# A change to a kernel

A Trainium2 kernel in Tile for eight cores. Each change is traced through the code before it is run; then its result is given, and at the end why.

## The inputs

From the reference program:

~~~python
D_MODEL = 1024
BATCH = 1
SEQ = 1024
DEPTH = 2
N_A = DEPTH // 2
N_B = DEPTH - N_A
HEAD_DIM = 64
N_HEADS = D_MODEL // HEAD_DIM
N_META = 16
BLOCK = 128
PAD = BLOCK - N_META
D_DECAY_LORA = max(32, int(round(1.8 * D_MODEL ** 0.5 / 32)) * 32)
D_AAA_LORA = max(32, int(round(1.8 * D_MODEL ** 0.5 / 32)) * 32)
D_MV_LORA = max(32, int(round(1.3 * D_MODEL ** 0.5 / 32)) * 32)
D_GATE_LORA = max(32, int(round(0.6 * D_MODEL ** 0.8 / 32)) * 32)
D_FF = int(math.ceil(8 * D_MODEL / 3 / 256)) * 256
CONV_WIDTH = 3
GN_EPS = 64e-5
RMS_EPS = 1e-6
kernel_name = "yoco_rwkv7_stickbreaking_hybrid"
~~~

The reference program's inputs, by name, type and shape, before any split over the cores:

~~~text
x: bfloat16 [1, 1024, 1024]
meta_tokens: bfloat16 [16, 1024]
norm_mix_g: bfloat16 [2, 1024]
norm_ffn_g: bfloat16 [2, 1024]
ffn_up: bfloat16 [2, 1024, 5632]
ffn_conv_w: bfloat16 [2, 3, 5632]
ffn_conv_b: bfloat16 [2, 5632]
ffn_down: bfloat16 [2, 2816, 1024]
rw_mix: bfloat16 [1, 6, 1024]
rw_wr: bfloat16 [1, 1024, 1024]
rw_wk: bfloat16 [1, 1024, 1024]
rw_wv: bfloat16 [1, 1024, 1024]
rw_wo: bfloat16 [1, 1024, 1024]
rw_w0: bfloat16 [1, 1024]
rw_w1: bfloat16 [1, 1024, 64]
rw_w2: bfloat16 [1, 64, 1024]
rw_a0: bfloat16 [1, 1024]
rw_a1: bfloat16 [1, 1024, 64]
rw_a2: bfloat16 [1, 64, 1024]
rw_g1: bfloat16 [1, 1024, 160]
rw_g2: bfloat16 [1, 160, 1024]
rw_kk: bfloat16 [1, 1024]
rw_ka: bfloat16 [1, 1024]
rw_rk: bfloat16 [1, 16, 64]
rw_lnx_g: bfloat16 [1, 1024]
rw_lnx_b: bfloat16 [1, 1024]
rw_v0: bfloat16 [0, 1024]
rw_v1: bfloat16 [0, 1024, 32]
rw_v2: bfloat16 [0, 32, 1024]
kv_norm_g: bfloat16 [1024]
sb_wk: bfloat16 [1024, 1024]
sb_wv: bfloat16 [1024, 1024]
sb_wq: bfloat16 [1, 1024, 1024]
sb_wo: bfloat16 [1, 1024, 1024]
final_norm_g: bfloat16 [1024]
~~~

## The kernel

This version passes the check below. Parts that the changes do not touch are left out, as marked.

~~~python
from contextlib import ExitStack
import numpy as np
import concourse.bass as bass
from concourse import mybir
from concourse.kernels.custom_comms.mesh import tile_mesh_alltoall_device
from concourse.libnrt import PhysicalAddress, get_dma_mask_from_physical, logical_to_physical_core_id
AF = mybir.ActivationFunctionType
OP = mybir.AluOpType
BF = mybir.dt.bfloat16
HF = mybir.dt.float16
F32 = mybir.dt.float32
G8 = [list(range(8))]
L, D, NM, T, NC_ = 1040, 1024, 16, 130, 8
E0 = T + 4
E1 = T + 2
FF, F2 = 2816, 5632
C = 64
NCH = 17
LP = NCH * C
NPAIR = 9
LN2 = float(np.log(2.0))
GN_EPS, RMS_EPS = 64e-5, 1e-6
def input_shard_spec():
    ax = ("core_a", "core_b", "hbm")
    return {
        "rw_kk": (None, ax),
        "rw_ka": (None, ax),
        "rw_rk": (None, ax, None),
        "rw_lnx_g": (None, ax),
        "rw_lnx_b": (None, ax),
    }
# ... lines 32 to 35 left out
    ident = (p == c).astype(np.float32)
# ... lines 37 to 50 left out
def kernel(tc, ins, outs):
    nc = tc.nc
    V, A, P, PE = nc.vector, nc.scalar, nc.gpsimd, nc.tensor
# ... lines 54 to 56 left out
    def evac(out, in_):
        flip[0] ^= 1
        if flip[0]:
            A.copy(out, in_)
        else:
            V.tensor_copy(out, in_)
# ... lines 63 to 66 left out
    with cpool as cp, wpool as wp:
        def slab_rows(w2d, k0, n=4, gate=None, gate_fn=None):
            t = wp.tile([128, 4, 1024], BF, name="slab", tag="slab")
            if gate is not None:
                (gate_fn or P.tensor_copy)(t[0:1, 0, 0:1], gate)
            nc.sync.dma_start(out=t[:, 0:n, :], in_=w2d[k0 * 128:(k0 + n) * 128, :].rearrange("(k p) n -> p k n", p=128))
            return t
        def slab_cols(w2d, c0, gate=None):
            t = wp.tile([128, 8, 512], BF, name="slabc", tag="slab")
            if gate is not None:
                P.tensor_copy(t[0:1, 0, 0:1], gate)
            nc.sync.dma_start(out=t[:], in_=w2d[:, c0:c0 + 512].rearrange("(k p) n -> p k n", p=128))
            return t
        def two(w2d, gate=None, gate_fn=None):
            return [slab_rows(w2d, 0, gate=gate, gate_fn=gate_fn), slab_rows(w2d, 4)]
        def ksl(slabs, kt, m):
            return slabs[kt // 4][:, kt % 4, m * 128:(m + 1) * 128]
        cst = cp.tile([128, cnp.shape[1]], HF, name="cst")
        A.dma_start(out=cst[:, 0:128], in_=cdram[:, 0:128])
        A.preload_act_table_set("natural_log_exp_and_others")
        def cc(name):
            o, n = coff[name]
            return cst[:, o:o + n]
        ident = cc("ident")
        identb = cp.tile([128, 128], BF, name="identb")
        V.tensor_copy(identb[:], ident)
        ones = cp.tile([128, 128], BF, name="ones")
        V.memset(ones[:], 1.0)
        mb = cp.tile([128, E0], BF, name="mb")
        V.memset(mb[:], 1.0)
        V.memset(mb[:, 0:2], 0.0)
        epsr = cp.tile([128, 1], F32, name="epsr")
        V.memset(epsr[:], RMS_EPS)
        epsg = cp.tile([128, 1], F32, name="epsg")
        V.memset(epsg[:], GN_EPS)
        bkk = cp.tile([128, 1], F32, name="bkk")
        V.memset(bkk[:], 10.0 * LN2)
        H = cp.tile([128, 8, E0], F32, name="H")
        VT = cp.tile([128, 112], F32, name="VT")
        CV = [cp.tile([128, 4, 44], F32, name=f"CV{i}") for i in range(2)]
        YG = cp.tile([128, 4 + LP], HF, name="YG")
# ... lines 108 to 110 left out
        rcv = {}
        for nme in "kvrg":
            rcv[nme] = rp.tile([128, LP], HF, name=f"r_{nme}")
            P.memset(rcv[nme][:, L:LP], 0.0)
        rwa = rp.tile([128, 2, LP], HF, name="r_wa")
# ... lines 116 to 118 left out
        AR = p1.tile([128, 2, LP], BF, name="AR")
        ARc = AR[:].rearrange("p a (c s) -> p a c s", s=C)
        PP = p1.tile([128, NCH, C + 1], F32, name="PP")
        aF = p1.tile([128, NCH, C], HF, name="aF")
        bt = p1.tile([128, NCH, C], BF, name="bt")
        kt = p1.tile([128, NCH, C], BF, name="kt")
        bh = p1.tile([128, NCH, C], HF, name="bh")
        kh = p1.tile([128, NCH, C], HF, name="kh")
        bvb = p1.tile([128, LP], HF, name="bvb")
        SS = p1.tile([128, NCH + 1, C], HF, name="SS")
# ... lines 129 to 133 left out
        ET = mybir.EngineType
        with tc.sbuf_pool(name="p0", bufs=1) as sp, tc.psum_pool(name="q0", bufs=8) as pp, tc.manual_schedule(engines={ET.PE, ET.Activation, ET.DVE, ET.SP}):
            def bank(dt=F32):
                return pp.tile([128, 512 if dt is F32 else 1024], dt, name="bk", tag="bk")
            xa = sp.tile([128, 1024], BF, name="xa")
            xm = sp.tile([22, 1024], BF, name="xm")
            offx = nc.s_assert_within(pid * T - 20 * s1, 0, 890, skip_runtime_bounds_check_because="core 0 starts at 0, core 7 at 890")
            xin = ins["x"][0]
            vA = sp.tile([64, 128], BF, name="vA")
            vB = p1.tile([32, 128], BF, name="vB")
            vC = sp.tile([5, 128], BF, name="vC")
# ... lines 145 to 149 left out
            w1t = sp.tile([128, 8, 64], BF, name="w1t")
            a1t = sp.tile([128, 8, 64], BF, name="a1t")
            g1t = sp.tile([128, 8, 160], BF, name="g1t")
            w2t = sp.tile([65, 1024], BF, name="w2t")
            a2t = sp.tile([65, 1024], BF, name="a2t")
# ... lines 155 to 160 left out
            def vec(t, nm, r0, n):
                nc.sync.dma_start(out=t[r0:r0 + n, :], in_=ins[nm][:].flatten().rearrange("(r p) -> r p", p=128))
# ... lines 163 to 175 left out
            vt = sp.tile([128, 64], F32, name="vt")
            vtb = sp.tile([128, 64], BF, name="vtb")
# ... lines 178 to 180 left out
            sq = sp.tile([128, 1024], BF, name="sq")
            ss = sp.tile([128, 2], F32, name="ss")
            V.memset(ss[:], 1.0)
            A.activation(sq[:], xa[:], AF.Square, accum_out=ss[:, 0:1])
            nm_ = sp.tile([22, 1024], HF, name="nm_")
            V.scalar_tensor_tensor(nm_[:], xm[:], 1.0, xm[:], OP.mult, OP.mult, accum_out=ss[0:22, 1:2])
            rs = sp.tile([128, 2], F32, name="rs")
            A.activation(rs[:], ss[:], AF.Ln, scale=1.0 / D, bias=epsr[:])
            A.activation(rs[:], rs[:], AF.Exp, scale=-0.5)
            na = sp.tile([128, 1024], HF, name="na")
            V.tensor_scalar(na[:], xa[:], rs[:, 0:1], None, OP.mult)
            V.tensor_scalar(nm_[:], xm[:], rs[0:22, 1:2], None, OP.mult)
            def vb(i, n, k=8):
                return vtb[:, i:i + k].unsqueeze(2).to_broadcast([128, k, n])
            xpn = sp.tile([128, 8, 154], HF, name="xpn")
            V.memset(xpn[:, :, 0:4], 0.0)
            b2 = bank(HF)
            for k in range(8):
                PE.transpose(b2[:, k * 22:(k + 1) * 22], nm_[:, k * 128:(k + 1) * 128], ident[0:22, 0:22])
            for q in range(2):
                b = bank(HF)
                for k in range(4 * q, 4 * q + 4):
                    PE.transpose(b[:, (k % 4) * 128:(k % 4 + 1) * 128], na[:, k * 128:(k + 1) * 128], ident)
                if q == 0:
                    V.tensor_tensor(xpn[:, 0:4, 20:148], b[:, 0:512].rearrange("p (k t) -> p k t", k=4), vb(0, 128, 4), OP.mult)
# ... lines 206 to 212 left out
            xpr = sp.tile([128, 8, 154], BF, name="xpr")
# ... lines 214 to 218 left out
            for k in range(8):
                PE.transpose(br[:, k * 22:(k + 1) * 22], xm[:, k * 128:(k + 1) * 128], identb[0:22, 0:22])
            A.copy(xpr[:, :, 20:148], b[:].rearrange("p (k t) -> p k t", k=8))
            r2v = br[:, 0:176].rearrange("p (k t) -> p k t", k=8)
            A.copy(xpr[:, :, 148:154], r2v[:, :, 0:6])
            A.copy(xpr[:, :, 4:20], r2v[:, :, 6:22])
            P.tensor_copy(H[:], xpr[:, :, bass.ds(off, E0)])
            ng = sp.tile([128, 8, T], HF, name="ng")
            dx = sp.tile([128, 8, T], HF, name="dx")
            V.tensor_copy(ng[:], xpn[:, :, bass.ds(off + 4, T)])
            V.tensor_tensor(dx[:], xpn[:, :, bass.ds(off + 3, T)], ng[:], OP.subtract)
            def mix_tile():
                return sp.tile([128, 8, T], HF, name="mx", tag="mx", bufs=4)
            def mixed_v(i):
                m = mix_tile()
                for k in range(8):
                    V.scalar_tensor_tensor(m[:, k, :], dx[:, k, :], vt[:, 16 + 8 * i + k:17 + 8 * i + k], ng[:, k, :], OP.mult, OP.add)
                return m
            def mixed_a(i):
                m = mix_tile()
                for k in range(8):
                    A.activation(m[:, k, :], dx[:, k, :], AF.Copy, scale=vt[:, 16 + 8 * i + k:17 + 8 * i + k])
                V.tensor_tensor(m[:], m[:], ng[:], OP.add)
                return m
            def mixed_p(i):
                m = mix_tile()
                P.tensor_tensor(m[:], dx[:], vb(16 + 8 * i, T), OP.mult)
                P.tensor_tensor(m[:], m[:], ng[:], OP.add)
                return m
            sndt = [wp.tile([128, 4096], HF, name="slabh", tag="slab") for _ in range(2)]
            snd = {}
            swa = sndt[0][:, 0:16 * T].rearrange("p (a k t) -> p a k t", k=8, a=2)
            for i, nme in enumerate("krvg"):
                o = 16 * T if i == 0 else (i - 1) * 8 * T
                snd[nme] = sndt[1 if i else 0][:, o:o + 8 * T].rearrange("p (k t) -> p k t", k=8)
            def a2a(nme):
                tile_mesh_alltoall_device(tc, by8(rcv[nme]), snd[nme], replica_groups=G8)
            xr = mixed_p(0)
            xw = mixed_v(1)
# ... lines 258 to 264 left out
            tw = sp.tile([65, T], HF, name="tw")
            ta = sp.tile([65, T], HF, name="ta")
            V.memset(tw[64:65, :], 1.0)
            V.memset(ta[64:65, :], 1.0)
            A.activation(tw[0:64, :], b[0:64, 0:T], AF.Tanh)
            A.copy(ta[0:64, :], b2[0:64, 0:T])
            xk = mixed_v(2)
            for ia, (nme, w2, tt, sc) in enumerate((("w", w2t, tw, -0.5 * float(np.exp(-0.5))), ("a", a2t, ta, -0.5))):
                tmp = sp.tile([128, 8, T], F32, name="tmp", bufs=2)
                for g in range(3):
                    m0, n = 3 * g, min(3, 8 - 3 * g)
                    b = bank()
                    for j in range(n):
                        PE.matmul(b[:, j * T:(j + 1) * T], w2[:, (m0 + j) * 128:(m0 + j + 1) * 128], tt[:], start=True, stop=True)
                    A.activation(tmp[:, m0:m0 + n, :], b[:, 0:n * T].rearrange("p (m t) -> p m t", m=n), AF.Tanh, scale=0.5)
                V.tensor_scalar(swa[:, ia], tmp[:], sc, sc, OP.mult, OP.add)
            tile_mesh_alltoall_device(tc, rwa[:, :, 0:L].rearrange("p a (r t) -> p a r t", r=8), swa, "R P a S F -> S P a R F", replica_groups=G8)
            xg = mixed_a(5)
            def proj(dst, slabs, src, g0=0, g1=3):
                for g in range(g0, g1):
                    m0, n = 3 * g, min(3, 8 - 3 * g)
                    b = bank()
                    for j in range(n):
                        for k in range(8):
                            PE.matmul(b[:, j * T:(j + 1) * T], ksl(slabs, k, m0 + j), src[:, k, :], start=(k == 0), stop=(k == 7))
                    A.copy(dst[:, m0:m0 + n, :], b[:, 0:n * T].rearrange("p (m t) -> p m t", m=n))
            proj(snd["k"], wk, xk)
            a2a("k")
            xv = mixed_v(3)
            b = bank(BF)
# ... lines 295 to 303 left out
            gs = wp.tile([128, 4096], BF, name="slabg", tag="slab")
            g2a, g2b = gs[:, 0:1024], gs[0:32, 1024:2048]
            cvr = gs[0:88, 2048:2560].rearrange("p (l a t) -> p l a t", l=2, a=2)
            tg1 = p1.tile([128, T], HF, name="tg1")
            tg2 = p1.tile([32, T], HF, name="tg2")
            A.activation(tg1[:], b[:, 0:T], AF.Tanh, scale=0.5)
            A.activation(tg2[:], b2[0:32, 0:T], AF.Tanh, scale=0.5)
            wv = [slab_rows(ins["rw_wv"][0], 0, gate=tg2[0:1, 0:1], gate_fn=A.copy)]
            V.tensor_scalar(tg1[:], tg1[:], 0.5, 0.5, OP.mult, OP.add)
            V.tensor_scalar(tg2[:], tg2[:], 0.5, 0.5, OP.mult, OP.add)
            A.preload_act_table_set("natural_log_exp_and_others")
            proj(snd["r"], wr, xr, 0, 2)
            ksq = bt
            A.activation(fl(ksq), rcv["k"][:], AF.Square, scale=kkv)
            proj(snd["r"], wr, xr, 2, 3)
            a2a("r")
            wv.append(slab_rows(ins["rw_wv"][0], 4, gate=snd["r"][0:1, 7, 0:1], gate_fn=A.copy))
            nc.sync.dma_start(out=g2a, in_=ins["rw_g2"][0, 0:128, :])
            nc.sync.dma_start(out=g2b, in_=ins["rw_g2"][0, 128:160, :])
            for nm, r0, n in (("norm_ffn_g", 0, 16), ("kv_norm_g", 16, 8), ("final_norm_g", 24, 8)):
                vec(vB, nm, r0, n)
            for l in range(2):
                nc.sync.dma_start(out=cvr[:, l, 0, :], in_=ins["ffn_conv_w"][l, 0:2, :].flatten().rearrange("(r p) -> r p", p=128))
                nc.sync.dma_start(out=cvr[0:44, l, 1, :], in_=ins["ffn_conv_w"][l, 2, :].rearrange("(r p) -> r p", p=128))
                nc.sync.dma_start(out=cvr[44:88, l, 1, :], in_=ins["ffn_conv_b"][l, :].rearrange("(r p) -> r p", p=128))
            cum = wp.tile([128, 2048], F32, name="slabf", tag="slab")[:, 0:LP]
            Pinv = wp.tile([128, 2048], F32, name="slabf", tag="slab")[:, 0:LP].rearrange("p (c s) -> p c s", s=C)
            rn = wp.tile([128, 2048], F32, name="slabf", tag="slab")[:, 0:LP]
            hb = wp.tile([128, 4096], HF, name="slabh", tag="slab")
# ... lines 333 to 339 left out
            k2 = wp.tile([128, 4096], HF, name="slabh", tag="slab")[:, 0:LP].rearrange("p (c s) -> p c s", s=C)
            k2f = k2.rearrange("p c s -> p (c s)")
            kam = sp.tile([128, 2], F32, name="kam")
# ... lines 343 to 346 left out
            V.memset(k2[:, L // C, L % C:], 0.0)
            V.tensor_tensor(by8(k2f), by8(rcv["k"]), by8(fl(t1)), OP.mult)
            for o, n in pieces:
                b = bank()
                PE.matmul(b[:, 0:n], cc("bones"), fl(ksq)[:, o:o + n], start=True, stop=True)
                V.tensor_scalar(rn[:, o:o + n], b[:, 0:n], 1e-24, float(2.0 ** 20), OP.max, OP.mult)
            for sl in (slice(0, 512), slice(512, LP)):
                A.activation(rn[:, sl], rn[:, sl], AF.Ln)
                A.activation(rn[:, sl], rn[:, sl], AF.Exp, scale=-0.5, bias=bkk[:])
            def keys1(lo, hi):
                V.scalar_tensor_tensor(kknf[:, lo:hi], rcv["k"][:, lo:hi], kkv, rn[:, lo:hi], OP.mult, OP.mult)
                hl = min(hi, L)
                V.tensor_tensor(nbf[:, lo:hl], kknf[:, lo:hl], rwa[:, 1, lo:hl], OP.mult)
            def keys2(lo, hi):
                c0, c1 = lo // C, hi // C
                V.tensor_tensor(aF[:, c0:c1], kkn[:, c0:c1], PP[:, c0:c1, 0:C], OP.mult)
                A.copy(ARc[:, 0, c0:c1], aF[:, c0:c1])
                V.tensor_tensor(bt[:, c0:c1], nb[:, c0:c1], Pinv[:, c0:c1], OP.mult)
                V.tensor_tensor(kt[:, c0:c1], k2[:, c0:c1], Pinv[:, c0:c1], OP.mult)
            def keys3(lo, hi):
                c0, c1 = lo // C, hi // C
                V.tensor_tensor(ARc[:, 1, c0:c1], rv["r"][:, c0:c1], PP[:, c0:c1, 1:C + 1], OP.mult)
            def keys4(lo, hi):
                c0, c1 = lo // C, hi // C
                V.tensor_tensor(bh[:, c0:c1], nb[:, c0:c1], Ph[:, c0:c1], OP.mult)
                V.tensor_tensor(kh[:, c0:c1], k2[:, c0:c1], Ph[:, c0:c1], OP.mult)
# ... lines 373 to 377 left out
            for kh_ in range(2):
                for g in range(3):
                    m0, n = 3 * g, min(3, 8 - 3 * g)
                    for j in range(n):
                        for k in range(4 * kh_, 4 * kh_ + 4):
                            PE.matmul(bvs[g][:, j * T:(j + 1) * T], ksl(wv, k, m0 + j), xv[:, k, :], start=(k == 0 and j == 0), stop=(k == 7), skip_group_check=True)
                    if kh_:
                        A.copy(snd["v"][:, m0:m0 + n, :], bvs[g][:, 0:n * T].rearrange("p (m t) -> p m t", m=n))
            a2a("v")
            brk = p1.tile([128, 128], HF, name="brk")
            mones = p1.tile([128, 128], HF, name="mones")
            cen = p1.tile([128, 128], HF, name="cen")
            gl = p1.tile([128, LP], HF, name="gl")
            bog = p1.tile([128, LP], HF, name="bog")
            V.tensor_scalar(brk[:], cc("bones"), rkv, None, OP.mult)
            V.tensor_scalar(mones[:], cc("bones"), 1.0 / 64, None, OP.mult)
            V.scalar_tensor_tensor(cen[:], cc("bones"), -1.0 / 64, ident, OP.mult, OP.add)
            def prep():
                keys1(512, LP)
                keys4(0, 512)
                yield
                keys2(512, LP)
                yield
                keys3(512, LP)
                keys4(512, LP)
                V.tensor_tensor(ch(bvb), rv["r"], k2, OP.mult)
                yield
                for g in range(3):
                    m0, n = 3 * g, min(3, 8 - 3 * g)
                    b = b1()
                    for j in range(n):
                        PE.matmul(b[:, j * T:(j + 1) * T], g2a[:, (m0 + j) * 128:(m0 + j + 1) * 128], tg1[:], start=True, stop=False)
                        PE.matmul(b[:, j * T:(j + 1) * T], g2b[:, (m0 + j) * 128:(m0 + j + 1) * 128], tg2[:], start=False, stop=True)
                    A.copy(snd["g"][:, m0:m0 + n, :], b[:, 0:n * T].rearrange("p (m t) -> p m t", m=n))
                    yield
                a2a("g")
                for l in range(2):
                    b = b1(BF)
                    PE.transpose(b[:, 0:88], cvr[:, l, 0, :], identb[0:88, 0:88])
                    PE.transpose(b[:, 88:176], cvr[:, l, 1, :], identb[0:88, 0:88])
                    if l == 0:
                        PE.transpose(b[:, 256:288], vB[:], identb[0:32, 0:32])
                        V.tensor_copy(VT[:, 16:48], b[:, 256:288])
                    A.copy(CV[l][:], b[:, 0:176].rearrange("p (a m) -> p a m", a=4))
                    yield
                yield
                yield
                P.tensor_scalar(gl[:], rcv["g"][:], lgv, None, OP.mult)
            wo0 = two(ins["rw_wo"][0], rcv["v"][0:1, 0:1], A.copy)
        with ExitStack():
            np_ = [128] * 8 + [64]
            flat = lambda t: t[:].rearrange("p c s -> p (c s)")
            btf, ktf, bhf, khf, aFf = flat(bt), flat(kt), flat(bh), flat(kh), flat(aF)
            with tc.sbuf_pool(name="p1b", bufs=5) as st, tc.psum_pool(name="q1b", bufs=8) as pp:
                def b1(dt=F32):
                    return pp.tile([128, 512 if dt is F32 else 1024], dt, name="b1", tag="b1")
                load = {"A": 0.0, "V": 0.0}
                def ev(out, in_, cols):
                    ca, cv = load["A"] + cols * 0.83 + 60, load["V"] + cols * 1.04 + 65
                    if ca <= cv:
                        load["A"] = ca
                        A.copy(out, in_)
                    else:
                        load["V"] = cv
                        V.tensor_copy(out, in_)
                def mm(out, l, r, start=False):
                    PE.matmul(out, l, r, start=start, stop=True, skip_group_check=True)
                hsl = [slice(64 * h, 64 * h + 64) for h in range(2)]
                def scan_chunk(c, QG):
                    j = c % 2
                    b = b1()
                    for h in range(2):
                        mm(b[hsl[h], 0:64], ident[hsl[h], hsl[h]], QG[hsl[h], j, 2, :], True)
                    for h in range(2):
                        mm(b[hsl[h], 0:64], QG[hsl[h], j, 0, :], SS[hsl[h], c, :])
                    V.scalar_tensor_tensor(SS[:, c + 1, :], SS[:, c, :], PP[:, c, C:C + 1], b[:, 0:64], OP.mult, OP.add)
                    load["V"] += 200
                fin = ((0, 512), (512, 384), (896, 192))
                def bonus(g):
                    o, n = fin[g]
                    bb = b1()
                    PE.matmul(bb[:, 0:n], brk[:], bvb[:, o:o + n], start=True, stop=True)
                    bo = st.tile([128, 512], HF, name="bo", bufs=1)
                    V.tensor_tensor(bo[:, 0:n], bb[:, 0:n], rcv["v"][:, o:o + n], OP.mult)
                    V.scalar_tensor_tensor(bog[:, o:o + n], bo[:, 0:n], lbv, rcv["g"][:, o:o + n], OP.add, OP.mult)
                    load["V"] += 2 * n
                    yield
                def finish(g, y):
                    o, n = fin[g]
                    yc = b1()
                    PE.matmul(yc[:, 0:n], cen[:], y[:, 0:n], start=True, stop=True)
                    y2 = st.tile([128, 512], BF, name="y2", bufs=2)
                    A.activation(y2[:, 0:n], yc[:, 0:n], AF.Square)
                    yg = st.tile([128, 512], HF, name="yg", bufs=2)
                    V.tensor_tensor(yg[:, 0:n], yc[:, 0:n], gl[:, o:o + n], OP.mult)
                    yield
                    va = b1()
                    PE.matmul(va[:, 0:n], mones[:], y2[:, 0:n], start=True, stop=True)
                    rs2 = st.tile([128, 512], F32, name="rs2", bufs=2)
                    A.activation(rs2[:, 0:n], va[:, 0:n], AF.Ln, bias=epsg[:])
                    rs3 = st.tile([128, 512], HF, name="rs3", bufs=2)
                    A.activation(rs3[:, 0:n], rs2[:, 0:n], AF.Exp, scale=-0.5)
                    yield
                    V.tensor_tensor(yg[:, 0:n], yg[:, 0:n], rs3[:, 0:n], OP.mult)
                    V.tensor_tensor(YG[:, 4 + o:4 + o + n], yg[:, 0:n], bog[:, o:o + n], OP.add)
                ys = [None] * 3
                def pair(p):
                    n = np_[p]
                    t0 = 128 * p
                    nch = n // 64
                    cd = [(c, d) for d in range(2) for c in range(nch)]
                    MK = st.tile([128, 2, 5, 64], HF, name="MK", bufs=9)
                    for d in range(2):
                        b = b1()
                        bv = b[:, 0:320].rearrange("p (a t) -> p a t", a=5)
                        for o in (0, 2, 4):
                            for c in range(nch):
                                hs = hsl[c ^ d]
                                tt = slice(t0 + 64 * c, t0 + 64 * c + 64)
                                if o < 4:
                                    mm(bv[hsl[c], o:o + 2, :], (ktf if o else btf)[hs, tt], AR[hs, :, tt], o == 0)
                                else:
                                    mm(bv[hsl[c], 4, :], AR[hs, 0, tt], btf[hs, tt])
                        V.tensor_tensor(MK[0:n, d], bv[0:n], cc("mask")[0:n].rearrange("p (a t) -> p a t", a=5), OP.mult)
                    load["V"] += 800
                    yield
                    def np_tile():
                        b = b1()
                        return b[:, 0:384].rearrange("p (h a t) -> p h a t", h=2, a=3), st.tile([128, 2, 3, 64], HF, name="NP", bufs=14)
                    bv, cur = np_tile()
                    for c, d in cd:
                        mm(bv[hsl[c], d, 0, :], MK[hsl[c], d, 0, :], MK[hsl[c], d, 4, :], d == 0)
                    for c, d in cd:
                        mm(bv[hsl[c], d, 1, :], MK[hsl[c], d, 4, :], MK[hsl[c], d, 0, :])
                    for c in range(nch):
                        mm(bv[hsl[c], :, 2, :], ident[hsl[c], hsl[c]], MK[hsl[c], :, 0, :])
                    for c in range(nch):
                        mm(bv[hsl[c], :, 2, :], ident[hsl[c], hsl[c]], cc("i64")[hsl[c]].unsqueeze(1).to_broadcast([64, 2, 64]))
                    ev(cur[0:n], bv[0:n], 384)
                    yield
                    for it in range(1, 5):
                        bv, nxt = np_tile()
                        last = it == 4
                        for c, d in cd:
                            mm(bv[hsl[c], d, 1 if last else 0, :], cur[hsl[c], d, 1, :], cur[hsl[c], d, 0, :], d == 0)
                        lo = 2 if last else 1
                        for c, d in cd:
                            mm(bv[hsl[c], d, lo:3, :], cur[hsl[c], d, 0, :], cur[hsl[c], d, lo:3, :])
                        for c in range(nch):
                            mm(bv[hsl[c], :, 2, :], ident[hsl[c], hsl[c]], cur[hsl[c], :, 2, :])
                        lo = 1 if last else 0
                        ev(nxt[0:n, :, lo:3, :], bv[0:n, :, lo:3, :], 128 * (3 - lo))
                        cur = nxt
                        yield
                    TM = st.tile([128, 4, 128], HF, name="TM", bufs=6)
                    b = b1(HF)
                    for i, src in enumerate((rcv["v"][:, t0:t0 + n], aFf[:, t0:t0 + n], bhf[:, t0:t0 + n], khf[:, t0:t0 + n])):
                        PE.transpose(b[0:n, i * 128:(i + 1) * 128], src, ident)
                    ev(TM[0:n], b[0:n, 0:512].rearrange("p (a c) -> p a c", a=4), 512)
                    b = b1()
                    bv = b[:, 0:256].rearrange("p (a h t) -> p a h t", a=2, h=2)
                    TX = st.tile([128, 2, 2, 64], HF, name="TX", bufs=6)
                    UW = st.tile([128, 2, 128], HF, name="UW", bufs=6)
                    QG = st.tile([128, 2, 4, 64], HF, name="QG", bufs=8)
                    for c, d in cd:
                        mm(bv[hsl[c], 0, d, :], cur[hsl[c], d, 1, :], cur[hsl[c], d, 2, :], d == 0)
                    for c in range(nch):
                        mm(bv[hsl[c], 0], ident[hsl[c], hsl[c]], cur[hsl[c], :, 2, :])
                    for c, d in cd:
                        mm(bv[hsl[c], 1, d, :], MK[hsl[c], d, 2, :], TM[hsl[c], 0, hsl[c ^ d]])
                    ev(TX[0:n], bv[0:n], 256)
                    yield
                    b = b1()
                    bv = b[:, 0:256].rearrange("p (h a t) -> p h a t", h=2, a=2)
                    for c, d in cd:
                        mm(bv[hsl[c], d, 0, :], TX[hsl[c], 0, d, :], TX[hsl[c], 1, d, :], d == 0)
                    for c, d in cd:
                        mm(bv[hsl[c], d, 1, :], TX[hsl[c], 0, d, :], TM[hsl[c], 1, hsl[c ^ d]])
                    ev(UW[0:n].rearrange("p h (a t) -> p h a t", a=2), bv[0:n], 256)
                    yield
                    bc = [b1() for _ in range(nch)]
                    for i in range(6):
                        if nch == 1 and i in (0, 2, 3):
                            continue
                        for d in range(2):
                            for c in range(nch):
                                hs, rs_ = hsl[c ^ d], hsl[c]
                                U, W = UW[rs_, d, 0:64], UW[rs_, d, 64:128]
                                TMi = lambda a: TM[rs_, a, hs]
                                l, r, o = ((W, TMi(2), 0), (W, MK[rs_, d, 1, :], 1), (TMi(2), U, 2), (TMi(3), TMi(0), 2), (U, MK[rs_, d, 1, :], 3), (TMi(0), MK[rs_, d, 3, :], 3))[i]
                                mm(bc[c][hs, 64 * o:64 * o + 64], l, r, i == 0 or (nch == 1 and i == 1))
                    for c in range(nch):
                        if nch == 2:
                            ev(QG[:, c].rearrange("p a t -> p (a t)"), bc[c][:, 0:256], 256)
                        else:
                            for o in (1, 3):
                                ev(QG[:, c, o, :], bc[c][:, 64 * o:64 * o + 64], 64)
                    yield
                    ready[p] = post(p, n, nch, QG)
                def post(p, n, nch, QG):
                    for c in range(2 * p, min(2 * p + nch, NCH - 1)):
                        scan_chunk(c, QG)
                        yield
                    g = 0 if p < 4 else 1 if p < 7 else 2
                    if ys[g] is None:
                        ys[g] = st.tile([128, 512], HF, name="ysb", bufs=3)
                    b = b1()
                    o = (p - (0, 4, 7)[g]) * 128
                    for j in range(nch):
                        tt = slice(128 * p + 64 * j, 128 * p + 64 * j + 64)
                        for h in range(2):
                            mm(b[hsl[h], 64 * j:64 * j + 64], SS[hsl[h], 2 * p + j, :], QG[hsl[h], j, 1, :], j == 0)
                        for h in range(2):
                            mm(b[hsl[h], 64 * j:64 * j + 64], SS[hsl[h], 2 * p + j, :], AR[hsl[h], 1, tt])
                    V.tensor_tensor(ys[g][:, o:o + n].rearrange("p (a t) -> p a t", t=64), b[:, 0:n].rearrange("p (a t) -> p a t", t=64), QG[:, 0:nch, 3, :], OP.add)
                    load["V"] += 200
                    if p in (3, 6, 8):
                        yield
                        yield from finish(g, ys[g])
                ready = {}
                order = [0, 1, 2, 3, 4, 5, 6, 7, 8]
                live, tick, done, tail = [], 0, 0, []
                while live or order or done < NPAIR or tail:
                    if order:
                        live.append(pair(order.pop(0)))
                    if tick == 0:
                        live.append(prep())
                    if tick in (11, 13, 15):
                        live.append(bonus((tick - 11) // 2))
                    tick += 1
                    for gen in list(live):
                        if next(gen, "end") == "end":
                            live.remove(gen)
                    if done in ready and len(tail) < 3:
                        tail.append(ready.pop(done))
                        done += 1
                    for gen in list(tail):
                        if next(gen, "end") == "end":
                            tail.remove(gen)
        p1stack.close()
        rstack.close()
        def a2a_tokens(sp, bank, src_ap, ne, name):
            wb = bank()
            for _ in range(9):
                PE.matmul(wb[:, 0:3 * ne], ones[:], src_ap[:, 0:3, :], start=True, stop=True)
            r = sp.tile([128, 8, ne], HF, name="rcv" + name)
            tile_mesh_alltoall_device(tc, r[:], src_ap, replica_groups=G8)
            return r
        def windows(buf, start, ne):
            a = buf[:, start:start + ne].unsqueeze(1).to_broadcast([128, 8, ne])
            return bass.AP(a.tensor, a.offset, [a.ap[0], [T, 8], [1, ne]])
        def add_proj(sp, bank, slabs, src, hv, ne):
            for g in range(3):
                m0, n = 3 * g, min(3, 8 - 3 * g)
                b = bank()
                for j in range(n):
                    for k in range(8):
                        PE.matmul(b[:, j * ne:(j + 1) * ne], ksl(slabs, k, m0 + j), src[:, k, :], start=(k == 0), stop=(k == 7))
                V.tensor_tensor(hv[:, m0:m0 + n, :], hv[:, m0:m0 + n, :], b[:, 0:n * ne].rearrange("p (m t) -> p m t", m=n), OP.add)
        def rstd(sp, bank, hv, ne, warm=0):
            b = bank()
            sq = sp.tile([128, 8, E0], BF, name="sqn")
# ... lines 640 to 644 left out
            for _ in range(warm):
                PE.matmul(wb[:, 0:3 * ne], ones[:], sq[:, 0:3, 0:ne], start=True, stop=True)
            r = sp.tile([128, E0], F32, name="rstd")
            A.activation(r[:, 0:ne], b[:, 0:ne], AF.Ln, scale=1.0 / D, bias=epsr[:])
            A.activation(r[:, 0:ne], r[:, 0:ne], AF.Exp, scale=-0.5)
            return r
        def prescaled(sp, hv, gi, ne, name):
            t = sp.tile([128, 8, ne], F32, name=name)
            for k in range(8):
                V.tensor_scalar(t[:, k, :], hv[:, k, :], VT[:, gi + k:gi + k + 1], None, OP.mult)
            return t
        def normed(out, hg, r, ne):
            for k in (0, 2, 4, 6):
                V.tensor_tensor(out[:, k:k + 2, :], hg[:, k:k + 2, :], r[:, 0:ne].unsqueeze(1).to_broadcast([128, 2, ne]), OP.mult)
        fw = {}
        def ffn_loads(lay, n0=0, n1=17, gate=None):
            up, dn = ins["ffn_up"][lay], ins["ffn_down"][lay]
            cb, dsl = fw.setdefault(lay, ({}, {}))
            for n, i in list(enumerate((0, 5, 6, "d0", 1, 7, "d1", 2, 8, "d2", 3, 9, "d3", 4, 10, "d4", "d5")))[n0:n1]:
                gt = gate if n < 10 else None
                if isinstance(i, int):
                    cb[i] = slab_cols(up, 512 * i, gt)
                else:
                    j = int(i[1])
                    dsl[j] = slab_rows(dn, 4 * j, min(4, 22 - 4 * j), gate=gt)
        def ffn(lay, hv, ne, mask, extra=None):
            no = ne - 2
# ... lines 672 to 676 left out
            with tc.sbuf_pool(name="ff", bufs=1) as sp, tc.psum_pool(name="fq", bufs=5) as pp, tc.manual_schedule(engines={mybir.EngineType.Activation}):
                def bank():
                    return pp.tile([128, 512], F32, name="bk", tag="bk")
# ... lines 680 to 684 left out
                hn = sp.tile([128, 8, ne], HF, name="hn")
                normed(hn, hg, r, ne)
                act = sp.tile([128, 22, no], HF, name="act")
                acc = [pp.tile([128, 512], F32, name=f"acc{i}", bufs=1) for i in range(3)]
# ... lines 689 to 696 left out
                def conv(m):
                    b = pre[m] if m in pre else bank()
                    for k in range(0 if m not in pre else 8, 8):
                        PE.matmul(b[:, 0:ne], cb[m // 4][:, k, (m % 4) * 128:(m % 4) * 128 + 128], hn[:, k, :], start=(k == 0), stop=(k == 7))
                    t = sp.tile([128, no], F32, name="cv", bufs=8)
                    A.activation(t[:], b[:, 2:ne], AF.Identity, scale=w[:, 2, m:m + 1], bias=w[:, 3, m:m + 1])
                    V.scalar_tensor_tensor(t[:], b[:, 1:ne - 1], w[:, 1, m:m + 1], t[:], OP.mult, OP.add)
                    V.scalar_tensor_tensor(t[:], b[:, 0:no], w[:, 0, m:m + 1], t[:], OP.mult, OP.add)
                    return t
                def gated(i, tg, tv):
                    sg = sp.tile([128, no], F32, name="sg", bufs=4)
                    A.activation(sg[:], tg[:], AF.Silu)
                    V.tensor_tensor(act[:, i, :], sg[:], tv[:], OP.mult)
                def down(i):
                    for m in range(8):
                        PE.matmul(acc[m // 3][:, (m % 3) * no:(m % 3) * no + no], dsl[i // 4][:, i % 4, m * 128:(m + 1) * 128], act[:, i, :], start=(i == 0 and m % 3 == 0), stop=(i == 21), skip_group_check=True)
                hist = []
                for i in range(22):
                    tg = conv(i)
                    tv = conv(22 + i)
                    hist.append((i, tg, tv))
                    if i >= 1:
                        gated(*hist[i - 1])
# ... lines 720 to 726 left out
                for g in range(3):
                    n = min(3, 8 - 3 * g)
                    V.tensor_tensor(ho[:, 3 * g:3 * g + n, :], ho[:, 3 * g:3 * g + n, :], acc[g][:, 0:n * no].rearrange("p (m t) -> p m t", m=n), OP.add)
            return ho
        with tc.sbuf_pool(name="w0", bufs=1) as sp, tc.psum_pool(name="w0q", bufs=4) as pp:
            bank = lambda: pp.tile([128, 512], F32, name="bk", tag="bk")
            yr = a2a_tokens(sp, bank, windows(YG, 0, E0), E0, "y")
            add_proj(sp, bank, wo0, yr, H, E0)
        rstack = ExitStack()
        rp = rstack.enter_context(tc.sbuf_pool(name="rcv1", bufs=1))
        rkq = rp.tile([128, 2, L], HF, name="r1_kq")
        rcv = {"v": rp.tile([128, L], HF, name="r1_v"), "k": rkq[:, 0, :], "q": rkq[:, 1, :]}
        OG = rp.tile([128, 2 + L], HF, name="OG")
# ... lines 740 to 743 left out
        def load_qkv():
            for n, w in (("k", ins["sb_wk"]), ("q", ins["sb_wq"][0]), ("v", ins["sb_wv"])):
                wsb[n] = []
                for i in range(2):
                    t = wp2.tile([128, 4, 1024], BF, name=f"w2_{n}{i}")
                    P.tensor_copy(t[0:1, 0, 0:1], H[0:1, 7, 0:1])
                    nc.sync.dma_start(out=t[:], in_=w[i * 512:(i + 1) * 512, :].rearrange("(k p) n -> p k n", p=128))
                    wsb[n].append(t)
        h2 = ffn(0, H, E0, None, load_qkv)
        wo1 = two(ins["sb_wo"][0])
        with tc.sbuf_pool(name="qk", bufs=1) as sp, tc.psum_pool(name="qkp", bufs=4) as pp, tc.manual_schedule(engines={mybir.EngineType.Activation}):
            bank = lambda: pp.tile([128, 512], F32, name="bk", tag="bk")
# ... lines 756 to 760 left out
            skq = sp.tile([128, 2, 8, T], HF, name="skq")
            xkv = sp.tile([128, 8, T], HF, name="xkv")
            xq = sp.tile([128, 8, T], HF, name="xq")
            normed(xkv, hgk, r, T)
            normed(xq, hgq, r, T)
            for nme, src in (("k", xkv), ("q", xq), ("v", xkv)):
                dst = sp.tile([128, 8, T], HF, name="s1v") if nme == "v" else skq[:, "kq".index(nme)]
                for g in range(3):
                    m0, n = 3 * g, min(3, 8 - 3 * g)
                    b = bank()
                    for j in range(n):
                        for k in range(8):
                            PE.matmul(b[:, j * T:(j + 1) * T], ksl(wsb[nme], k, m0 + j), src[:, k, :], start=(k == 0), stop=(k == 7))
                    bv = b[:, 0:n * T].rearrange("p (m t) -> p m t", m=n)
                    if nme == "q":
                        A.mul(dst[:, m0:m0 + n, :], bv, 0.125)
                    else:
                        evac(dst[:, m0:m0 + n, :], bv)
                if nme == "q":
                    tile_mesh_alltoall_device(tc, rkq[:].rearrange("p a (r t) -> p a r t", r=8), skq[:], "R P a S F -> S P a R F", replica_groups=G8)
                elif nme == "v":
                    tile_mesh_alltoall_device(tc, rcv["v"][:].rearrange("p (r t) -> p r t", r=8), dst[:], replica_groups=G8)
        wstack.close()
        ffn_loads(1, 0, 17, rcv["v"][0:1, 0:1])
        groups = [(0, 384), (384, 384), (768, 272)]
        with tc.sbuf_pool(name="at", bufs=1) as sp, tc.psum_pool(name="atq", bufs=3) as pp, tc.manual_schedule(engines={mybir.EngineType.Activation}):
            vtok = sp.tile([128, 9, 128], HF, name="vtok")
            for g in range(2):
                ks = range(8 * g, min(9, 8 * g + 8))
                b = pp.tile([128, 1024], HF, name="O", bufs=2)
                for k in ks:
                    n = min(128, L - 128 * k)
                    PE.transpose(b[0:n, (k % 8) * 128:(k % 8) * 128 + 128], rcv["v"][:, 128 * k:128 * k + n], ident)
                n = 128 if g == 0 else 16
                V.tensor_copy(vtok[0:n, ks[0]:ks[-1] + 1, :], b[0:n, 0:128 * len(ks)].rearrange("p (k c) -> p k c", c=128))
            am2 = cc("am").unsqueeze(1).to_broadcast([128, 2, 128])
            units = {}
            for q0, qn in groups:
                for kb in range((q0 + qn - 1) // 128, -1, -1):
                    kn = min(128, L - 128 * kb)
                    qs = max(q0, 128 * kb)
                    n = q0 + qn - qs
                    diag = 128 * kb >= q0
                    dn_ = min(128, n)
                    z = pp.tile([128, 2, 512], F32, name="z2")
                    for h in range(2):
                        hs = slice(64 * h, 64 * h + 64)
                        PE.matmul(z[0:kn, h, 0:n], rcv["k"][hs, 128 * kb:128 * kb + kn], rcv["q"][hs, qs:qs + n], start=True, stop=True)
                    ls = sp.tile([128, 2, n], HF, name=f"ls{q0}_{kb}")
                    sb_ = sp.tile([128, 2, n], HF, name=f"sb{q0}_{kb}")
# ... lines 811 to 815 left out
                    s32 = sp.tile([128, 2, 384], F32, name="s32", bufs=3)
# ... lines 817 to 829 left out
            def step(sd):
                q0, qn = sd["q0"], sd["qn"]
                if sd["first"]:
                    sd["D"] = pp.tile([128, 2, 512], F32, name="z2")
                    sd["O"] = pp.tile([128, 512], F32, name="O", bufs=2)
# ... lines 835 to 840 left out
                e = sp.tile([128, 2, 384], F32, name="e", bufs=3)
# ... lines 842 to 845 left out
                wt = sp.tile([128, 2, 384], HF, name="wt", bufs=3)
# ... lines 847 to 867 left out
        with tc.sbuf_pool(name="w1", bufs=1) as sp, tc.psum_pool(name="w1q", bufs=4) as pp:
            bank = lambda: pp.tile([128, 512], F32, name="bk", tag="bk")
# ... lines 870 to 872 left out
        mb1 = cp.tile([128, E1], BF, name="mb1")
        V.tensor_copy(mb1[:], mb[:, bass.ds(2 * s1, E1)])
        gp = tc.sbuf_pool(name="gather", bufs=1)
        ga = gp.__enter__().tile([65, 8, 2, 1024], BF, name="ga")
        P.memset(ga[:], 0.0)
        h4 = ffn(1, h2, E1, mb1[:])
        with tc.sbuf_pool(name="fin", bufs=1) as sp, tc.psum_pool(name="finq", bufs=4) as pp:
            bank = lambda dt=F32: pp.tile([128, 512 if dt is F32 else 1024], dt, name="bk", tag="bk")
            hgf = prescaled(sp, h4, 40, T, "hgf")
            r = rstd(sp, bank, h4, T)
            fn = sp.tile([128, 8, T], BF, name="fn")
            normed(fn, hgf, r, T)
            om = sp.tile([65, 2, 1024], BF, name="om")
# ... lines 886 to 909 left out
~~~

## The check

Each version is built for the chip and then run in the instruction-level simulator with its race detector on. The run must end, and the outputs must be finite and agree with the reference within bounds. A version can fail by a data race, a semaphore race, a deadlock, NaN or inf, wrong values, a read of memory that it has not written, or a refusal by the build. The simulator fills memory that was never written with NaN and refuses most reads of bytes that still belong to an earlier tile. Tile gives a tile its slot at its first write; tiles of one tag take their slots in the order in which the code first writes them, while other ready work may be reordered; a deadlock over slots is found when the kernel is built. The race detector takes semaphore waits and drains, with what follows from them, as order. Queue order serves between TensorE's matmuls and transposes, except in the row-tile case below; on another engine it does not order a compute instruction's write after an earlier compute instruction's read, whatever the distance. It also counts as data races, when nothing orders them, two engines on one PSUM bank and 32-partition quadrant, reads included; two matmuls from different row tiles of one tiling mode into one bank and quadrant; and two Pool instructions in which different Q7 cores both read or both write the same 16 partitions, the cores being counted from each operand's start partition. A wait on an engine's compute instruction covers its earlier compute instructions. Most reads of SBUF or PSUM bytes last written under another tensor's name are refused, padding included.

## Change 1, to the kernel above

~~~diff
--- before.py
+++ after.py
@@ -392,6 +392,17 @@
             V.tensor_scalar(brk[:], cc("bones"), rkv, None, OP.mult)
             V.tensor_scalar(mones[:], cc("bones"), 1.0 / 64, None, OP.mult)
             V.scalar_tensor_tensor(cen[:], cc("bones"), -1.0 / 64, ident, OP.mult, OP.add)
+            def gate():
+                for g in range(3):
+                    m0, n = 3 * g, min(3, 8 - 3 * g)
+                    b = b1()
+                    for j in range(n):
+                        PE.matmul(b[:, j * T:(j + 1) * T], g2a[:, (m0 + j) * 128:(m0 + j + 1) * 128], tg1[:], start=True, stop=False)
+                        PE.matmul(b[:, j * T:(j + 1) * T], g2b[:, (m0 + j) * 128:(m0 + j + 1) * 128], tg2[:], start=False, stop=True)
+                    A.copy(snd["g"][:, m0:m0 + n, :], b[:, 0:n * T].rearrange("p (m t) -> p m t", m=n))
+                    yield
+                a2a("g")
+                yield
             def prep():
                 keys1(512, LP)
                 keys4(0, 512)
@@ -402,15 +413,6 @@
                 keys4(512, LP)
                 V.tensor_tensor(ch(bvb), rv["r"], k2, OP.mult)
                 yield
-                for g in range(3):
-                    m0, n = 3 * g, min(3, 8 - 3 * g)
-                    b = b1()
-                    for j in range(n):
-                        PE.matmul(b[:, j * T:(j + 1) * T], g2a[:, (m0 + j) * 128:(m0 + j + 1) * 128], tg1[:], start=True, stop=False)
-                        PE.matmul(b[:, j * T:(j + 1) * T], g2b[:, (m0 + j) * 128:(m0 + j + 1) * 128], tg2[:], start=False, stop=True)
-                    A.copy(snd["g"][:, m0:m0 + n, :], b[:, 0:n * T].rearrange("p (m t) -> p m t", m=n))
-                    yield
-                a2a("g")
                 for l in range(2):
                     b = b1(BF)
                     PE.transpose(b[:, 0:88], cvr[:, l, 0, :], identb[0:88, 0:88])
@@ -423,7 +425,7 @@
                 yield
                 yield
                 P.tensor_scalar(gl[:], rcv["g"][:], lgv, None, OP.mult)
-            wo0 = two(ins["rw_wo"][0], rcv["v"][0:1, 0:1], A.copy)
+            wo0 = two(ins["rw_wo"][0], rcv["g"][0:1, 0:1])
         with ExitStack():
             np_ = [128] * 8 + [64]
             flat = lambda t: t[:].rearrange("p c s -> p (c s)")
@@ -529,11 +531,14 @@
                         ev(nxt[0:n, :, lo:3, :], bv[0:n, :, lo:3, :], 128 * (3 - lo))
                         cur = nxt
                         yield
-                    TM = st.tile([128, 4, 128], HF, name="TM", bufs=6)
-                    b = b1(HF)
-                    for i, src in enumerate((rcv["v"][:, t0:t0 + n], aFf[:, t0:t0 + n], bhf[:, t0:t0 + n], khf[:, t0:t0 + n])):
-                        PE.transpose(b[0:n, i * 128:(i + 1) * 128], src, ident)
-                    ev(TM[0:n], b[0:n, 0:512].rearrange("p (a c) -> p a c", a=4), 512)
+                    TM = st.tile([128, 2, 4, 64], HF, name="TM", bufs=6)
+                    for d in range(2):
+                        b = b1(HF)
+                        for i, src in enumerate((rcv["v"], aFf, bhf, khf)):
+                            for c in range(nch):
+                                hs = hsl[c ^ d]
+                                PE.transpose(b[hsl[c], 64 * i:64 * i + 64], src[hs, t0 + 64 * c:t0 + 64 * c + 64], ident[hs, hs])
+                        ev(TM[0:n, d], b[0:n, 0:256].rearrange("p (a c) -> p a c", a=4), 256)
                     b = b1()
                     bv = b[:, 0:256].rearrange("p (a h t) -> p a h t", a=2, h=2)
                     TX = st.tile([128, 2, 2, 64], HF, name="TX", bufs=6)
@@ -544,7 +549,7 @@
                     for c in range(nch):
                         mm(bv[hsl[c], 0], ident[hsl[c], hsl[c]], cur[hsl[c], :, 2, :])
                     for c, d in cd:
-                        mm(bv[hsl[c], 1, d, :], MK[hsl[c], d, 2, :], TM[hsl[c], 0, hsl[c ^ d]])
+                        mm(bv[hsl[c], 1, d, :], MK[hsl[c], d, 2, :], TM[hsl[c], d, 0, :])
                     ev(TX[0:n], bv[0:n], 256)
                     yield
                     b = b1()
@@ -552,7 +557,7 @@
                     for c, d in cd:
                         mm(bv[hsl[c], d, 0, :], TX[hsl[c], 0, d, :], TX[hsl[c], 1, d, :], d == 0)
                     for c, d in cd:
-                        mm(bv[hsl[c], d, 1, :], TX[hsl[c], 0, d, :], TM[hsl[c], 1, hsl[c ^ d]])
+                        mm(bv[hsl[c], d, 1, :], TX[hsl[c], 0, d, :], TM[hsl[c], d, 1, :])
                     ev(UW[0:n].rearrange("p h (a t) -> p h a t", a=2), bv[0:n], 256)
                     yield
                     bc = [b1() for _ in range(nch)]
@@ -563,7 +568,7 @@
                             for c in range(nch):
                                 hs, rs_ = hsl[c ^ d], hsl[c]
                                 U, W = UW[rs_, d, 0:64], UW[rs_, d, 64:128]
-                                TMi = lambda a: TM[rs_, a, hs]
+                                TMi = lambda a: TM[rs_, d, a, :]
                                 l, r, o = ((W, TMi(2), 0), (W, MK[rs_, d, 1, :], 1), (TMi(2), U, 2), (TMi(3), TMi(0), 2), (U, MK[rs_, d, 1, :], 3), (TMi(0), MK[rs_, d, 3, :], 3))[i]
                                 mm(bc[c][hs, 64 * o:64 * o + 64], l, r, i == 0 or (nch == 1 and i == 1))
                     for c in range(nch):
@@ -602,6 +607,7 @@
                         live.append(pair(order.pop(0)))
                     if tick == 0:
                         live.append(prep())
+                        live.append(gate())
                     if tick in (11, 13, 15):
                         live.append(bonus((tick - 11) // 2))
                     tick += 1
~~~

### Trace

1. The hunks in order.
 - Hunk 1 adds a generator `gate()`: three banks from `b1()`, matmuls of `g2a`/`g2b` with `tg1`/`tg2`, `A.copy` into `snd["g"]`, a yield per group, then `a2a("g")` and a last yield.
 - Hunk 2 removes the same block from `prep()`.
 - Hunk 3 changes `wo0`: the gate operand goes from `rcv["v"][0:1, 0:1]` through `A.copy` to `rcv["g"][0:1, 0:1]` with the default `P.tensor_copy`. It touches two tiles of tag "slab".
 - Hunk 4 changes `TM` from `[128, 4, 128]` to `[128, 2, 4, 64]`. It uses two HF banks per pair instead of one, with 64x64 transposes, and two `ev` calls of 256 columns.
 - Hunks 5, 6 and 7 re-index the reads of `TM` to `TM[.., d, a, :]`.
 - Hunk 8 appends `gate()` to `live` at tick 0.

2. Names for `gate()`. `b1` is bound later, in the `q1b` block, but the generator body first runs inside the loop after that binding. The name `gate` also occurs as a parameter of `slab_rows`, `slab_cols`, `two` and `ffn_loads`; a parameter is local, so nothing is shadowed. `tg1`, `tg2`, `g2a`, `g2b` and `snd` are all bound before the loop, and the first four are written before it.

3. Trips of the loop. At tick 0 `live` is pair 0, `prep`, `gate`. `gate` does g=0 at tick 0 (m0=0, n=3), g=1 at tick 1 (m0=3, n=3), g=2 at tick 2 (m0=6, n=2), issues `a2a("g")` at tick 3 and ends at tick 4. Each bank takes at most 3*130 = 390 of 512 fp32 columns.
 `prep` now runs: tick 0 keys1/keys4, tick 1 keys2, tick 2 keys3/keys4/bvb, tick 3 l=0, tick 4 l=1, ticks 5 and 6 bare yields, tick 7 the `gl` line. Does `P.tensor_scalar(gl[:], rcv["g"][:], ...)` still follow the exchange? Tick 7 is after tick 3, and columns L:LP come from the memset, so it reads written bytes. `bonus` starts at tick 11 and reads `rcv["g"]` and `bvb` (tick 2): also later.

4. Does any pair now run ahead of its keys? Pair 4 starts at tick 4; it needs `keys2(512, LP)` (tick 1) and `keys3(512, LP)` (tick 2). The first `TM` is built on pair 0's seventh call, tick 6, after `keys4` in ticks 0 and 2. Order in the code holds, and Tile draws the semaphores from it.

5. Hunk 3, in trace order. `two(ins["rw_wo"][0], rcv["g"][0:1, 0:1])` is called immediately, when the line is reached, not from a generator. Its first call runs
 `(gate_fn or P.tensor_copy)(t[0:1, 0, 0:1], gate)`, which reads partition 0, column 0 of `rcv["g"]`.
 Who has written that element by then? Writers of `rcv["g"]` in the printed lines are `P.memset(rcv[nme][:, L:LP], 0.0)`, which covers columns 1040 to 1087 only, and `a2a("g")`, which writes through `by8(rcv["g"])`. Before the change, `a2a("g")` was in `prep()`; after it, it is in `gate()`. Both are generators first advanced by `while live or order ...`, which stands after the `wo0` line. The old operand was different: `a2a("v")` is a plain call printed above `brk`, so `rcv["v"][0:1, 0:1]` had a writer when `wo0` was built.

6. Could the scheduler place the copy after the exchange? Tile's dependencies follow the traced accesses: here the read comes first and the exchange's write comes second, a write-after-read. The exchange is made to wait for the copy, never the reverse. Pool being absent from the `manual_schedule` engine set gives freedom only between independent work. So on every schedule the copy reads column 0 before any local or remote core has filled it.

7. Do other tiles supply the bytes? `rcv["g"]` is its own tile in `rp`, with its slot taken at the memset; bytes written under another name would not count in any case. Lines 116 to 118 are left out; the printed loop over "kvrg" initialises only the padding, and the printed lines give no write of column 0. The read is therefore of an element never written.

8. Does the bad value matter? The copy puts it in `t[0:1, 0, 0:1]`, and the `nc.sync.dma_start` that follows overwrites `t[:, 0:n, :]`, ordered behind the copy as a write after a write. The weights would come out right, so no wrong output follows. The read itself is still a failure under the check, before its value could go anywhere.

9. Slot deadlock from hunk 3? The gate copy formerly sat in ScalarE's manual order, whose region ends before the loop; the `wk` and `wr` slabs are last read in that region, so slots for the `wo0` slabs can come free without any of the loop's `A.copy` work. Moving the copy to Pool keeps the same first-write position in the tag. Its operand has no producer before it, so it waits only for the slot. No cycle arises. The operand is SBUF, which Pool may access.

10. Hunk 4, geometry. For d=0, c=0 reads partitions 0-63 and writes 0-63; c=1 reads 64-127 and writes 64-127. For d=1, c=0 reads 64-127 and writes 0-63; c=1 reads 0-63 and writes 64-127. Do two row tiles meet in one bank and quadrant? The d=1 set uses another `b1()` bank, and within one bank each output half has a single row tile, so quadrants 0-1 and 2-3 stay apart. The Trainium skill's PSUM page says that is the separation needed between row tiles.

11. Transpose details. The sources `rcv["v"]`, `aFf`, `bhf`, `khf` and `ident` are all HF, and so is the bank. Runs of 64 two-byte elements start on multiples of 128 bytes, so the 4-byte pairing rule of the PSUM page is met. `ident[64:128, 64:128]` is again an identity. `ev` reads columns 0-255, all of them written (i=0..3).
 Last trip, p=8: n=64, nch=1, t0=1024, source columns 1024 to 1087, output partitions 0-63 for both d; `TM[0:64, d]` is complete.

12. Hunks 5 to 7. The old `TM[rs_, a, hsl[c ^ d]]` was channel half c^d of source a, tokens of half c. The new `TM[hsl[c], d, a, :]` holds exactly that. `TMi` is called within the tuple in the same iteration, so `d` is current. Size per partition is 2*4*64*2 = 1024 bytes, as 4*128*2 was.

13. PSUM slots. The extra bank per pair is evacuated by `ev` in the same tick, and each `gate` bank by its `A.copy`; each of these releases depends on instructions traced earlier than the next first write in the tag. No cycle over 8 slots is visible.

14. Weighing. Transposes, re-indexing and the tick order of `gate()` all close. Left standing is the gate operand of `wo0`: its read of `rcv["g"][0:1, 0:1]` precedes the only writer of column 0 on every schedule. A NaN would be the value carried, but the refused or uninitialised read is met first, and the NaN would be overwritten. The forecast is a failure by a read of unwritten memory.

Verdict before the run: it reads memory that it has not written, or goes out of bounds (chance of passing: 4 in 100).

### Result

The version read memory that it had not written, or went out of bounds.

~~~text
concourse.bass_interp.WorkerFailure: Worker process crashed during simulation: 1 (exit code 1), 6 (exit code 1), 8 (exit code 1)
Worker 1 raised RuntimeError: Attempt to read data for sbuf tensor r_g_138 (id: 21) accessed memory that's uninitialized
(The other workers' errors are in this exception's `raised`, and on stderr.)
~~~

## Trying a fix

Step 5 found this fault: `r_g_138` is `rcv["g"]`, and worker 1's uninitialised read is the immediate `wo0` gate read. A repair can trace that read after `a2a("g")`; placing `two` in `gate()` keeps both the new operand and Pool. The other workers' errors are not shown.

~~~diff
--- before.py
+++ after.py
@@ -403,4 +403,5 @@
                     yield
                 a2a("g")
+                wo0.extend(two(ins["rw_wo"][0], rcv["g"][0:1, 0:1]))
                 yield
             def prep():
@@ -426,5 +427,5 @@
                 yield
                 P.tensor_scalar(gl[:], rcv["g"][:], lgv, None, OP.mult)
-            wo0 = two(ins["rw_wo"][0], rcv["g"][0:1, 0:1])
+            wo0 = []
         with ExitStack():
             np_ = [128] * 8 + [64]
~~~

At tick 3 the copy follows the exchange in the trace, so it waits for column 0. `wo0` holds both slabs before `add_proj`. The new risk is the later first write of two "slab" tiles: earlier holders have printed uses up to tick 4, but none depends on `wo0`, and no other printed slab is first written in between. The new transposes and the earlier exchange have not been reached by a full run, so a hidden fault remains possible. Chance of passing: 83 in 100.

The patched version passed the check.

The run confirms that the read of `rcv["g"]` now follows its writer, and that the 64x64 transposes and the earlier exchange pass the simulator; the patched version was not run on a chip. The patch cures the fault and keeps the new operand and Pool. The first `wo0` load now waits for the "g" exchange, as the new operand asks. No hunk was tested alone.

## Why change 1 failed

The rule that decides the case, that a copy's read of never-written bytes is refused, comes from the check. Before the change the operand was `rcv["v"][0:1, 0:1]`, and `a2a("v")` stands above it as a plain call, so that element had a writer. Only the checker objects: the copied value is overwritten by the slab's own `nc.sync.dma_start(out=t[:, 0:n, :], ...)`. The gate would have lost its purpose of delaying that load until an exchange has filled its operand, and the "g" exchange would have waited for the copy (not run).

The trace in hindsight. The forecast was right. Steps 5 and 6 decided it, and step 8's account of the value being overwritten also stands.

Step 10 claims too much for the PSUM page of the Trainium skill: the page reports the measured collision between row tiles in one bank and quadrant, but it also quotes the vendor that different row tiles may not access one bank at the same time.

Step 7 leaned in part on left-out lines; the message, with the patched version's pass, settles that they do not write column 0. That pass settles the doubts on the 64x64 transposes for the simulator, not for the chip. The doubt on slots in the failing version was settled by its own build, since a deadlock over slots is found there and the run reached the simulator. The patched version writes the `wo0` slabs later in the code, and its own build settled the same doubt for that place.

To carry over. When an operand that only delays a load is switched to another buffer, and that buffer's writer sits in a generator, find the advance of the generator that reaches the writer and check that it comes before the read in the traced order.
